# A change to a kernel

A Trainium2 kernel in Tile for eight cores. Each change is traced through the code before it is run; then its result is given, and at the end why.

## The inputs

From the reference program:

~~~python
D_MODEL = 1024
BATCH = 1
SEQ = 256
DEPTH = 2
N_MEM = 256
XA_HEADS = 4
XA_HEAD_DIM = D_MODEL // XA_HEADS
HEAD_DIM = 64
DIL_GROUPS = ((128, 1), (512, 4), (2048, 16))
N_DIL = len(DIL_GROUPS)
HEADS_PER_GROUP = 8
ATT_WIDTH = N_DIL * HEADS_PER_GROUP * HEAD_DIM
ATT_OUT = HEADS_PER_GROUP * HEAD_DIM
SSD_EXPAND = 2
SSD_INNER = SSD_EXPAND * D_MODEL
SSD_HEAD_DIM = 64
SSD_HEADS = SSD_INNER // SSD_HEAD_DIM
SSD_STATE = 128
SSD_GROUPS = 8
SSD_CONV = 4
SSD_CHUNK = 128
SSD_CONV_CH = SSD_INNER + 2 * SSD_GROUPS * SSD_STATE
N_BRANCH = 2
IN_WIDTH = 3 * ATT_WIDTH + SSD_INNER + SSD_CONV_CH + SSD_HEADS + N_BRANCH * D_MODEL
D_FF = 2816
N_SUBNORMS = 8
EPS = 1e-6
kernel_name = "hybrid_dilated_attn_ssd_macaron_trunk"
~~~

The reference program's inputs, by name, type and shape, before any split over the cores:

~~~text
x: bfloat16 [1, 256, 1024]
mem: bfloat16 [1, 256, 1024]
norm_g: bfloat16 [2, 8, 1024]
ffn1_gate: bfloat16 [2, 1024, 2816]
ffn1_up: bfloat16 [2, 1024, 2816]
ffn1_down: bfloat16 [2, 2816, 1024]
w_in: bfloat16 [2, 1024, 12832]
b_gate: bfloat16 [2, 2048]
conv_w: bfloat16 [2, 4, 4096]
conv_b: bfloat16 [2, 4096]
dt_bias: bfloat16 [2, 32]
a_log: bfloat16 [2, 32]
d_skip: bfloat16 [2, 32]
ssd_norm_g: bfloat16 [2, 2048]
w_att_out: bfloat16 [2, 512, 1024]
w_ssd_out: bfloat16 [2, 2048, 1024]
w_o: bfloat16 [2, 1024, 1024]
mem_norm_g: bfloat16 [2, 1024]
xa_wq: bfloat16 [2, 1024, 1024]
xa_wk: bfloat16 [2, 1024, 1024]
xa_wv: bfloat16 [2, 1024, 1024]
xa_wo: bfloat16 [2, 1024, 1024]
ffn2_gate: bfloat16 [2, 1024, 2816]
ffn2_up: bfloat16 [2, 1024, 2816]
ffn2_down: bfloat16 [2, 2816, 1024]
~~~

## The kernel

This version passes the check below. Parts that the changes do not touch are left out, as marked.

~~~python
import numpy as np
import ml_dtypes
import concourse.bass as bass
from concourse import mybir
F32 = mybir.dt.float32
BF = mybir.dt.bfloat16
ALU = mybir.AluOpType
ACT = mybir.ActivationFunctionType
AX = mybir.AxisListType
NEG = -1e30
GROUPS = [list(range(8))]
NLE = "natural_log_exp_and_others"
SILU = "silu_and_others"
def input_shard_spec():
    c8 = ("core_a", "core_b", "hbm")
    c4 = ("core_a", "core_b")
    return {
        "ffn1_gate": (None, None, c8),
        "ffn1_up": (None, None, c8),
        "ffn1_down": (None, c8, None),
        "ffn2_gate": (None, None, c8),
        "ffn2_up": (None, None, c8),
# ... lines 23 to 41 left out
    def add(name, a):
        nonlocal off
        cols[name] = (off, a.shape[1])
        parts.append(a.astype(np.float32))
        off += a.shape[1]
# ... lines 47 to 53 left out
    def amask(q0, nk):
        i = q0 + np.arange(128)[:, None]
        j = np.arange(nk)[None, :]
        d = i - j
        ms = [
            (d >= 0) & (d <= 128),
            (d >= 0) & (d % 4 == 0),
            (d >= 0) & (d % 16 == 0),
        ]
        return np.concatenate([np.where(m, 0.0, NEG) for m in ms], axis=1)
# ... lines 64 to 66 left out
class K:
    def __init__(self, tc, ins, outs):
        self.tc = tc
        self.nc = tc.nc
        self.ins = ins
        self.outs = outs
        self.switch = None
        self.since = []
        self.n_stream = 0
        self.flip = 0
    def act(self, out, in_, func, table=False, **kw):
        i = self.nc.scalar.activation(out, in_, func, **kw)
        if table:
            self.dep(i, self.switch)
            self.since.append(i)
        return i
    def dep(self, a, b):
        if b is None:
            return
        self.tc.add_manual_dep(
            a.ins,
            b.ins.name,
            mybir.DependencyInfo(mybir.DependencyClass.NoSync, mybir.DependencyReason.DATA),
            reason="activation table order",
        )
    def set_table(self, name):
        i = self.nc.scalar.preload_act_table_set(name)
        for s in self.since:
            self.dep(i, s)
        self.dep(i, self.switch)
        self.switch = i
        self.since = []
    def tt(self, out, a, b, op):
        return self.nc.vector.tensor_tensor(out, a, b, op)
    def mm(self, out, lhsT, rhs, start, stop, **kw):
        return self.nc.tensor.matmul(out, lhsT, rhs, start=start, stop=stop, **kw)
    def evac(self, out, in_, eng=None):
        if eng is None:
            eng = self.flip
            self.flip ^= 1
        if eng:
            return self.nc.scalar.copy(out, in_)
        return self.nc.vector.tensor_copy(out, in_)
    def c(self, name):
        o, n = self.cols[name]
        return self.cst[:, o : o + n]
    def psA(self, name):
        return self.pA.tile([128, 512], F32, name=name, tag="A")
    def psS(self, name):
        return self.pS.tile([128, 512], F32, name=name, tag="S")
    def warm(self, ps, n):
        w = self.c("ident").unsqueeze(1).to_broadcast([128, 4, 128])
        for _ in range(n):
            self.nc.tensor.matmul(ps[:, 0:512].rearrange("p (a b) -> p a b", a=4), self.c("ident"), w, start=True, stop=True)
    def qload(self, key, alloc, pieces):
        for i, (cost, fn) in enumerate(pieces):
            self.lq.append((key, cost, alloc if i == 0 else None, fn, i == len(pieces) - 1))
    def pop(self):
# ... lines 125 to 128 left out
        if self.gate is not None:
            self.tc.add_manual_dep(
# ... lines 131 to 138 left out
        return cost
    def pump(self, us, gate=None):
        if gate is not None:
            self.gate = gate
        while self.lq and us > 0:
            us -= self.pop()
    def need(self, key):
        while key not in self.loaded:
            self.pop()
        return self.tiles[key]
    def pieces(self, view, src, n, slow=1.0):
        v = src.rearrange("(k p) f -> p k f", p=128)
        K, F = v.shape[1], v.shape[2]
        out = []
        for k in range(0, K, n):
            m = min(K, k + n)
            def fn(t, k=k, m=m):
                return self.nc.sync.dma_start(out=view(t)[:, k:m, :], in_=v[:, k:m, :])
            out.append((slow * (m - k) * F * 256 / 330e3, fn))
        return out
    def psB(self, name):
        return self.pB.tile([128, 1024], F32, name=name, tag="B")
    def exchange(self, out, in_, **kw):
        tc = self.tc
        self.n_stream += 1
        with tc.collective(
            replica_groups=GROUPS, shared_outs=[out], sems=1, stream=f"x{self.n_stream}"
        ) as cc:
            (rv,) = cc.sems
            inc = cc.remote_dma_broadcast_einops(out, in_, remote_sem=rv, **kw)
            cc.wait_inc(rv, inc, acquire=[out])
    def a2a(self, out, in_):
        self.exchange(out, in_, rearrange="R P S F -> S P R F")
    def halves(self, name, tag):
        return [self.wk.tile([128, 8, 128], BF, name=f"{name}{h}", tag=tag, bufs=4) for h in range(2)]
    def uk(self, uT, k):
        return uT[k // 4][:].rearrange("p r (b t) -> p r b t", t=32)[:, :, k % 4, :]
    def gather(self, out, in_):
        self.exchange(out, in_, repeat="R P F -> S P R F")
    def g(self, l, n):
        return self.G[:, l * 64 + n * 8 : l * 64 + n * 8 + 8].unsqueeze(2).to_broadcast([128, 8, 32])
    def load_params(self, pid):
        nc, ins = self.nc, self.ins
        Q = self.cp.tile([64, 128], BF, name="Q")
# ... lines 183 to 195 left out
        self.dcol = self.cp.tile([128, 2, 2], BF, name="dcol")
# ... lines 197 to 203 left out
        self.dtb = self.cp.tile([128, 2, 4], BF, name="dtb")
        e.dma_start(out=self.dtb[:], in_=ins["dt_bias"][:, :].unsqueeze(0).to_broadcast([128, 2, 4]))
        self.al = self.cp.tile([128, 2, 4], BF, name="al")
        e.dma_start(out=self.al[:], in_=ins["a_log"][:, :].unsqueeze(0).to_broadcast([128, 2, 4]))
        self.Q = Q
    def params2(self):
        nc = self.nc
        ps = self.psS("psP")
        self.mm(ps[:, 0:64], self.Q[:], self.c("ident")[0:64, 0:64], True, True)
        self.PT = self.cp.tile([128, 64], F32, name="PT")
        nc.vector.tensor_copy(self.PT[:], ps[:, 0:64])
        nc.vector.tensor_scalar(self.PT[:, 40:44], self.PT[:, 40:44], 0.5, None, ALU.mult)
        self.dcf = self.cp.tile([128, 2, 2], F32, name="dcf")
        nc.vector.tensor_copy(self.dcf[:], self.dcol[:])
        self.expA = self.cp.tile([128, 2, 4], F32, name="expA")
        self.act(self.expA[:], self.al[:], ACT.Exp, table=True)
    def make_diag(self, l):
        d = self.cp.tile([128, 18, 128], BF, name=f"diag{l}", tag="diag", bufs=1)
        self.diag = d
        cols = [self.PT[:, 8 * t + 4 * l + k : 8 * t + 4 * l + k + 1] for t in range(4) for k in range(4)]
        cols += [self.dcf[:, l, t : t + 1] for t in range(2)]
        def part(lo, hi):
            for i in range(lo, hi):
                if i % 2:
                    self.nc.scalar.mul(d[:, i, :], self.c("ident"), cols[i])
                else:
                    self.nc.vector.tensor_scalar(d[:, i, :], self.c("ident"), cols[i], None, ALU.mult)
        return part
    def q_ffn(self, l, w):
        ins = self.ins
        def view(i):
            return lambda t: t[:, 2816 * i : 2816 * i + 2816].rearrange("p (k f) -> p k f", k=8)
        def down(t):
            return t[:, 5632:8704].rearrange("p (k f) -> p k f", k=3)
        src = ins[f"ffn{w}_down"][l]
        p = self.pieces(view(0), ins[f"ffn{w}_gate"][l], 2) + self.pieces(view(1), ins[f"ffn{w}_up"][l], 2)
        p += self.pieces(lambda t: down(t)[:, 0:2, :], src[0:256, :], 1)
        p.append((0.6, lambda t: self.nc.sync.dma_start(out=down(t)[0:96, 2, :], in_=src[256:352, :])))
        self.qload(f"ffn{w}_{l}", lambda: self.wp.tile([128, 8704], BF, name=f"ffn{w}_{l}", tag="ffn", bufs=2), p)
    def ffn_w(self, l, w):
        t = self.need(f"ffn{w}_{l}")
        r = {nm: t[:, 2816 * i : 2816 * i + 2816].rearrange("p (k f) -> p k f", k=8) for i, nm in enumerate(("gate", "up"))}
        r["down"] = t[:, 5632:8704].rearrange("p (k f) -> p k f", k=3)
        return r
    def w_in(self, l, pid, dst, n, off, stride, m, slow=1.0):
        return self.pieces(
            lambda t: t[:, :, dst : dst + n], self.ins["w_in"][l][:, bass.ds(pid * stride + off, n)], m, slow
        )
    def q_qkv(self, l, pid):
        p = []
        for j in range(3):
            for gi in range(3):
                dst = 1408 + 64 * gi if j == 2 else (1280 + 64 * j if gi == 2 else 1024 + 128 * j + 64 * gi)
                p += self.w_in(l, pid, dst, 64, 1536 * j + 512 * gi, 64, 4, 2.0)
        p += self.w_in(l, pid, 1600, 4, 10752, 4, 8, 4.0)
        self.qload(f"qkv{l}", lambda: self.wp.tile([128, 8, 1604], BF, name=f"win{l}", tag="win", bufs=1), p)
    def q_rest(self, l, pid):
        ins = self.ins
        def alias():
            return self.tiles[f"qkv{l}"]
        p = self.w_in(l, pid, 0, 256, 6656, 256, 2)
        p += self.w_in(l, pid, 256, 128, 8704, 128, 4)
        p += self.w_in(l, pid, 384, 128, 9728, 128, 4)
        p += self.w_in(l, pid, 512, 256, 4608, 256, 2)
        self.qload(f"xz{l}", alias, p)
        if l:
            self.q_xa(l)
        self.qload(
            f"watt{l}", lambda: self.wp.tile([64, 1024], BF, name=f"watt{l}", tag="watt", bufs=1),
            [(0.4, lambda t: self.nc.sync.dma_start(out=t[:], in_=ins["w_att_out"][l]))],
        )
        p = self.w_in(l, pid, 768, 128, 10784, 128, 4)
        p += self.w_in(l, pid, 896, 128, 11808, 128, 4)
        self.qload(f"gt{l}", alias, p)
        self.qload(
            f"wssd{l}", lambda: self.wp.tile([128, 2, 1024], BF, name=f"wssd{l}", tag="wssd", bufs=1),
            self.pieces(lambda t: t[:], ins["w_ssd_out"][l], 1),
        )
    def q_wo(self, l):
        p = []
        for h in range(2):
            p += self.pieces(lambda t, h=h: t[:, :, 512 * h : 512 * h + 512], self.ins["w_o"][l][:, 512 * h : 512 * h + 512], 1)
        self.qload(f"wo{l}", lambda: self.wp.tile([128, 8, 1024], BF, name=f"wo{l}", tag="wo", bufs=1), p)
    def q_xa(self, l):
        def view(i):
            return lambda t: t[:, 2048 * i : 2048 * i + 2048].rearrange("p (k f) -> p k f", k=8)
        names = ("xa_wq", "xa_wk", "xa_wv")
        p = []
        for i, nm in enumerate(names):
# ... lines 293 to 298 left out
        self.qload(f"xa{l}", lambda: self.wp.tile([128, 8192], BF, name=f"xa{l}", tag="ffn", bufs=2), p)
    def xa_w(self, l):
        t = self.need(f"xa{l}")
        ws = {nm: t[:, 2048 * i : 2048 * i + 2048].rearrange("p (k f) -> p k f", k=8) for i, nm in enumerate(("xa_wq", "xa_wk", "xa_wv"))}
        ws["xa_wo"] = t[:, 6144:8192].rearrange("p (k f) -> p k f", k=2)
        return ws
    def scale_wssd(self, l, ws):
        for t in range(2):
            self.nc.vector.tensor_scalar(ws[:, t, :], ws[:, t, :], self.PT[:, 44 + 2 * l + t : 45 + 2 * l + t], None, ALU.mult)
    def load_wo(self, l):
        wo = self.wp.tile([128, 8, 1024], BF, name=f"wo{l}", tag="wo", bufs=1)
        self.ld(wo[:], self.ins["w_o"][l], 1)
        return wo
    def load_xa(self, l):
        X = self.wp.tile([128, 8192], BF, name=f"xa{l}", tag="ffn", bufs=2)
        ws = {}
        for i, nm in enumerate(("xa_wq", "xa_wk", "xa_wv")):
            a = X[:, 2048 * i : 2048 * i + 2048].rearrange("p (k f) -> p k f", k=8)
            self.ld(a, self.ins[nm][l], 2)
            ws[nm] = a
        a = X[:, 6144:8192].rearrange("p (k f) -> p k f", k=2)
        self.ld(a, self.ins["xa_wo"][l], 1)
        ws["xa_wo"] = a
        return ws
    def q_mem(self):
        self.qload(
            "mem", lambda: self.wk.tile([128, 1024], BF, name="mem", tag="fr1"),
            [(0.8, lambda t: self.nc.sync.dma_start(out=t[:], in_=self.ins["mem"][0]))],
        )
    def mem_sq(self):
        self.mem = self.need("mem")
        self.memh = self.wk.tile([128, 1024], BF, name="memh", tag="xpre")
        self.memss = self.cp.tile([128, 1], F32, name="memss")
        self.nc.vector.scalar_tensor_tensor(self.memh[:], self.mem[:], 1.0, self.mem[:], ALU.mult, ALU.mult, accum_out=self.memss[:])
    def mem_norm(self):
        r = self.cp.tile([128, 1], F32, name="memr")
        self.act(r[:], self.memss[:], ACT.Ln, table=True, scale=1.0 / 1024, bias=self.eps[:])
        self.act(r[:], r[:], ACT.Exp, table=True, scale=-0.5)
        self.nc.vector.tensor_scalar(self.memh[:], self.mem[:], r[:], None, ALU.mult)
    def mem_T(self):
        mT = self.cp.tile([128, 8, 128], BF, name="memT")
        f = mT[:].rearrange("p k m -> p (k m)")
        for h in range(2):
            ps = self.psA("psmem")
            for k in range(4):
                self.mm(ps[:, k * 128 : k * 128 + 128], self.memh[:, (4 * h + k) * 128 : (4 * h + k) * 128 + 128], self.c("ident"), True, True)
            self.evac(f[:, 512 * h : 512 * h + 512], ps[:], h)
        self.memT = mT
    def mem_gain(self, l):
        mn = self.wk.tile([128, 8, 128], BF, name="memn", tag="fr1")
        for k in range(8):
            g = self.PT[:, 48 + 8 * l + k : 49 + 8 * l + k]
            if k % 3 == 2:
                self.nc.scalar.mul(mn[:, k, :], self.memT[:, k, :], g)
            else:
                self.nc.vector.tensor_scalar(mn[:, k, :], self.memT[:, k, :], g, None, ALU.mult)
        return mn
    def xa_q(self, ws):
        wqT = self.wk.tile([128, 2, 1024], BF, name="wqT")
        for d in range(2):
            for h in range(2):
                ps = self.psA("pswq")
                for i in range(4):
                    k = 4 * h + i
                    self.mm(ps[:, i * 128 : i * 128 + 128], ws["xa_wq"][:, k, d * 128 : d * 128 + 128], self.c("ident"), True, True)
                self.evac(wqT[:, d, 512 * h : 512 * h + 512], ps[:], h)
        ws["wqT"] = wqT
    def xa_kv(self, ws, mn):
        for i, (nm, sc) in enumerate((("xa_wk", 1.0 / 16), ("xa_wv", 1.0))):
            ps = self.psA("pskv")
            for d in range(2):
                for k in range(8):
                    self.mm(ps[:, d * 128 : d * 128 + 128], ws[nm][:, k, d * 128 : d * 128 + 128], mn[:, k, :], k == 0, k == 7)
            o = self.wk.tile([128, 2, 128], BF, name=f"T{nm}", tag=f"T{nm}")
            of = o[:].rearrange("p a b -> p (a b)")
            if i:
                self.nc.vector.tensor_copy(of, ps[:, 0:256])
            else:
                self.nc.scalar.mul(of, ps[:, 0:256], sc)
            ws["T" + nm] = o
    def xa_mm(self, ws):
        wqT, kT = ws["wqT"], ws["Txa_wk"]
        out = []
        for h in range(2):
            ps = self.psA("psav")
            for i in range(4):
                k = 4 * h + i
                for d in range(2):
                    self.mm(ps[:, i * 128 : i * 128 + 128], wqT[:, d, k * 128 : k * 128 + 128], kT[:, d, :], d == 0, d == 1)
            out.append(ps[:])
        vT, wo = ws["Txa_wv"], ws["xa_wo"]
        ps = self.psB("psvo")
        for f in range(2):
            for d in range(2):
                self.mm(ps[:, f * 512 : f * 512 + 512], vT[:, d, :], wo[:, d, f * 512 : f * 512 + 512], d == 0, d == 1)
            out.append(ps[:, f * 512 : f * 512 + 512])
        ws["ps"] = out
    def xa_send(self, l, ws):
        mine = self.wk.tile([128, 4, 512], BF, name="avm")
        ws["AV"] = []
        for i, e in enumerate((0, 1, 1, 1)):
            self.evac(mine[:, i, :], ws["ps"][i], e)
        ws["mine"] = mine
    def xa_go(self, l, ws, touch):
        mine = ws["mine"]
        if touch:
            self.nc.vector.tensor_copy(mine[:, :, 0:2], mine[:, :, 0:2])
        for i in range(4):
            AV = self.wp.tile([128, 8, 512], BF, name=f"AV{i}_{l}", tag=f"AV{i}", bufs=1)
            self.gather(AV[:], mine[:, i, :])
            ws["AV"].append(AV)
    def rstd(self, src, nwarm=2, then=None):
        sq = self.wk.tile([128, 8, 32], BF, name="nsq", bufs=2)
        self.act(sq[:], src, ACT.Square)
        if then:
            then()
        ms = self.psS("psms")
        self.warm(ms, nwarm)
        for b in range(8):
            self.mm(ms[:, 0:32], self.c("ones1024"), sq[:, b, :], b == 0, b == 7)
        ln = self.wk.tile([128, 32], F32, name="nln", bufs=2)
        self.act(ln[:], ms[:, 0:32], ACT.Ln, table=True, bias=self.eps[:])
        r = self.wk.tile([128, 32], F32, name="nrs", bufs=2)
        self.act(r[:], ln[:], ACT.Exp, table=True, scale=-0.5)
        return r[:].unsqueeze(1).to_broadcast([128, 8, 32])
    def residual(self, y, g):
        t = self.wk.tile([128, 8, 32], F32, name="rt", bufs=1)
        r = self.rstd(y, 2, lambda: self.tt(t[:], y, g, ALU.mult))
        t2 = self.wk.tile([128, 8, 32], F32, name="rt2", bufs=1)
        self.tt(t2[:], t[:], r, ALU.mult)
        hn = self.wk.tile([128, 8, 32], F32, name="h", bufs=2)
        self.tt(hn[:], t2[:], self.h[:], ALU.add)
        self.h = hn
    def prenorm(self, g):
        t = self.wk.tile([128, 8, 32], F32, name="pt", bufs=1)
        r = self.rstd(self.h[:], 4, lambda: self.tt(t[:], self.h[:], g, ALU.mult))
        us = []
        for h in range(2):
            u = self.wk.tile([128, 4, 32], BF, name=f"u{h}", bufs=2)
            self.tt(u[:], t[:, 4 * h : 4 * h + 4, :], r[:, 4 * h : 4 * h + 4, :], ALU.mult)
            us.append(u)
        return us
    def gather_u(self, us):
        uT = []
        for h in range(2):
            x = self.wk.tile([128, 8, 128], BF, name=f"uT{h}", bufs=1)
            self.gather(x[:], us[h][:].rearrange("p b t -> p (b t)"))
            uT.append(x)
        return uT
    def sum_recv(self, rv, nwarm=0, us=0):
        ps = self.psA("pssum")
        self.warm(ps, nwarm)
        for h in range(2):
            for r in range(8):
                m = self.mm(ps[:, h * 128 : h * 128 + 128], self.c("ident"), rv[h][:, r, :], r == 0, r == 7)
                if r == 0 and us and h == 1:
                    self.pump(us, m)
        return ps[:, 0:256].rearrange("p (b t) -> p b t", t=32)
    def start(self):
        nc, ins = self.nc, self.ins
        x = ins["x"][0]
        self.xt = []
        for t in range(2):
            xt = self.wk.tile([128, 1024], BF, name=f"xt{t}", tag=("L", "WT")[t])
            nc.sync.dma_start(out=xt[:], in_=x[128 * t : 128 * t + 128, :])
            self.xt.append(xt)
    def start_x32(self, pid):
        x32 = self.wk.tile([32, 1024], BF, name="x32", tag="wqT")
        self.nc.gpsimd.dma_start(out=x32[:], in_=self.ins["x"][0][bass.ds(pid * 32, 32), :])
        self.x32 = x32
    def start2(self):
        nc, ins = self.nc, self.ins
        xt = self.xt
        ss = self.cp.tile([128, 2], F32, name="xss")
        sb = self.cp.tile([128, 1], F32, name="xsb")
        xn = [self.wk.tile([128, 1024], BF, name=f"xn{t}", tag=("xc", "avm")[t]) for t in range(2)]
        self.act(xn[0][:], xt[0][:], ACT.Square, accum_out=ss[:, 0:1])
        nc.vector.scalar_tensor_tensor(xn[1][:, 0:512], xt[1][:, 0:512], 1.0, xt[1][:, 0:512], ALU.mult, ALU.mult, accum_out=ss[:, 1:2])
        self.act(xn[1][:, 512:1024], xt[1][:, 512:1024], ACT.Square, accum_out=sb[:])
        self.tt(ss[:, 1:2], ss[:, 1:2], sb[:], ALU.add)
        r = self.cp.tile([128, 2], F32, name="xr")
        self.act(r[:], ss[:], ACT.Ln, table=True, scale=1.0 / 1024, bias=self.eps[:])
        self.act(r[:], r[:], ACT.Exp, table=True, scale=-0.5)
        for t in range(2):
            nc.vector.tensor_scalar(xn[t][:], xt[t][:], r[:, t : t + 1], None, ALU.mult)
        ps = self.psS("psG")
        self.mm(ps[:, 0:128], self.NG[:], self.c("ident"), True, True)
        self.G = self.cp.tile([128, 128], F32, name="G")
        nc.vector.tensor_copy(self.G[:], ps[:, 0:128])
        uT = [self.wk.tile([128, 8, 128], BF, name=f"uT{h}", bufs=1) for h in range(2)]
        for b2 in range(4):
            ps = self.psA("psx") if b2 else self.ps0
            for j in range(2):
                b = 2 * b2 + j
                for t in range(2):
                    self.mm(ps[:, j * 256 + t * 128 : j * 256 + t * 128 + 128], xn[t][:, b * 128 : b * 128 + 128], self.c("ident"), True, True)
            for j in range(2):
                b = 2 * b2 + j
                src = ps[:, j * 256 : j * 256 + 256].rearrange("p (r t) -> p r t", t=32)
                gc = self.G[:, b : b + 1]
                if j:
                    nc.scalar.activation(self.uk(uT, b), src, ACT.Copy, scale=gc)
                else:
                    nc.vector.tensor_scalar(self.uk(uT, b), src, gc, None, ALU.mult)
        gv = self.G[:].rearrange("p (l n b) -> p l n b", l=2, n=8)
        nc.vector.tensor_scalar(gv[:, :, 1, :], gv[:, :, 1, :], 0.5, None, ALU.mult)
        nc.vector.tensor_scalar(gv[:, :, 7, :], gv[:, :, 7, :], 0.5, None, ALU.mult)
        return uT
    def start_h(self):
        nc = self.nc
        ps = self.psS("psh")
        for b in range(8):
            self.mm(ps[:, b * 32 : b * 32 + 32], self.x32[:, b * 128 : b * 128 + 128], self.c("ident")[0:32, 0:32], True, True)
        h = self.wk.tile([128, 8, 32], F32, name="h", bufs=2)
        nc.vector.tensor_copy(h[:], ps[:, 0:256].rearrange("p (b t) -> p b t", t=32))
        self.h = h
    def out_evac(self, send, ps, b2):
        sv = send[b2 // 2][:].rearrange("p d (b t) -> p b d t", t=32)
        self.evac(
            sv[:, 2 * (b2 % 2) : 2 * (b2 % 2) + 2, :, :],
            ps[:].rearrange("p (b d t) -> p b d t", b=2, t=32),
            b2 % 2,
        )
    def partial_out(self, name, pairs):
        send = self.halves(name + "s", "send")
        tiles = [self.psA("psd") for _ in range(4)]
        n = len(pairs)
        early = n - 1 if n > 1 else n
        recv = self.halves(name + "r", "recv")
        for rng in ((0, early), (early, n)) if early < n else ((0, n),):
            for b2 in range(4):
                for j in range(2):
                    b = 2 * b2 + j
                    for i in range(*rng):
                        W, y = pairs[i]
                        self.mm(tiles[b2][:, j * 256 : j * 256 + 256], W[:, b * 128 : b * 128 + 128], y, i == 0 and j == 0, i == n - 1, skip_group_check=True)
                if rng[1] == n:
                    self.out_evac(send, tiles[b2], b2)
                    if b2 % 2:
                        self.a2a(recv[b2 // 2][:], send[b2 // 2][:])
        return recv
    def ffn(self, uT, W, us, us2, slot=None, gate_first=False, mid=None):
        hT = self.wk.tile([128, 3, 256], BF, name="hT", tag="Pr1", bufs=1)
        ms = [128, 128, 96]
        pss = [self.psA("psg") for _ in range(3)]
        if not gate_first:
            self.warm(pss[0], 9)
        def proj(t, j, ks=range(8), first=True):
            M = ms[t]
            nm = ("gate", "up")[j]
            for k in ks:
                m = self.mm(
                    pss[t][:M, j * 256 : j * 256 + 256], W[nm][:, k, t * 128 : t * 128 + M], self.uk(uT, k),
                    first and k == 0, k == 7, skip_group_check=True,
                )
                if k == 4 and t == j == 0 and us:
                    self.pump(us, m)
        if gate_first:
            for t in range(3):
                proj(t, 0)
        for t in range(3):
            M = ms[t]
            if gate_first:
                proj(t, 1)
            elif t == 0:
                for ks in (range(4), range(4, 8)):
                    proj(t, 0, ks)
                    proj(t, 1, ks, False)
            else:
                proj(t, 0)
                proj(t, 1)
            s = self.wk.tile([128, 256], BF, name="sil", bufs=2)
            self.act(s[:M, :], pss[t][:M, 0:256], ACT.Silu, table=True)
            self.tt(hT[:M, t, :], s[:M, :], pss[t][:M, 256:512], ALU.mult)
            if mid:
                mid(t)
        self.set_table(NLE)
        rv = self.partial_out("f", [(W["down"][: ms[t], t, :], hT[: ms[t], t, :]) for t in range(3)])
        if slot:
            slot()
            return self.sum_recv(rv, 0, us2)
        return self.sum_recv(rv, 8, us2)
    def mixer(self, l, uT, diag, slots):
        nc = self.nc
        wk = self.wk
        PT = self.PT
        ident = self.c("ident")
        W = self.need(f"qkv{l}")
        def proj(ps, o, col, M, ks=range(8), first=True):
            for k in ks:
                m = self.mm(
                    ps[0:M, o : o + 256], W[:, k, col : col + M], self.uk(uT, k), first and k == 0, k == 7, skip_group_check=True
                )
                if k == 4 and col == 1024:
                    self.pump(slots["us"], m)
        ps = self.psA("psq")
        self.warm(ps, slots.get("warm", 9))
        for ks in (range(4), range(4, 8)):
            proj(ps, 0, 1024, 128, ks)
            proj(ps, 256, 1152, 128, ks, False)
        qk = wk.tile([128, 256], BF, name="qk", bufs=1)
# ... lines 600 to 610 left out
        xb = wk.tile([128, 2, 4], F32, name="xb", bufs=1)
        self.tt(xb[:], pv[:, :, 192:196], self.dtb[:, l, :].unsqueeze(1).to_broadcast([128, 2, 4]), ALU.add)
        ax = wk.tile([128, 2, 4], F32, name="ax", bufs=1)
# ... lines 614 to 616 left out
        v = wk.tile([128, 2, 192], BF, name="v", bufs=1)
        self.evac(v[:], pv[:, :, 0:192], 1)
        dt = wk.tile([128, 2, 4], F32, name="dt", bufs=1)
        nc.vector.scalar_tensor_tensor(dt[:], xb[:], 0.0, ax[:], ALU.max, ALU.add)
        a = wk.tile([128, 2, 4], F32, name="a", bufs=1)
# ... lines 622 to 624 left out
        ah = wk.tile([128, 2, 4], BF, name="ah", bufs=1)
        nc.vector.tensor_copy(ah[:], a[:])
        alo = wk.tile([128, 2, 4], BF, name="alo", bufs=1)
        self.tt(alo[:], a[:], ah[:], ALU.subtract)
        ps = self.psA("psq2")
        proj(ps, 0, 1280, 128)
        qk2 = wk.tile([64, 2, 256], BF, name="qk2", bufs=1)
# ... lines 632 to 638 left out
        for gi in range(3):
# ... lines 640 to 642 left out
        xpre = wk.tile([128, 4, 259], BF, name="xpre", bufs=1)
        nc.gpsimd.memset(xpre[:, :, 0:3], 0.0)
        def xproj(t2):
            ps = self.psA("psx")
            for j in range(2):
                proj(ps, j * 256, (2 * t2 + j) * 128, 128)
            return ps
# ... lines 650 to 652 left out
        for qt, (ps, n) in enumerate(((ps0, 384), (ps1, 768))):
            nm = wk.tile([128, 1], F32, name=f"nm{qt}", bufs=1)
# ... lines 655 to 657 left out
        for qt, (ps, n) in enumerate(((ps0, 384), (ps1, 768))):
            P = wk.tile([128, n], BF, name=f"Pr{qt}", tag=f"Pr{qt}", bufs=1)
            den = wk.tile([128, 1], F32, name=f"den{qt}", bufs=1)
# ... lines 661 to 665 left out
        psd = self.psS("psdec")
        self.mm(psd[:, 0:4], self.c("SL"), ah[:, 0, :], True, False)
        self.mm(psd[:, 0:4], self.c("SL"), alo[:, 0, :], False, True)
        dd = wk.tile([128, 4], F32, name="dd", bufs=1)
        self.act(dd[:], psd[:, 0:4], ACT.Exp, table=True)
        self.tt(dd[:], dd[:], dt[:, 0, :], ALU.mult)
        psn = self.psS("psncs")
        for x in (ah, alo):
            self.mm(psn[:, 0:8], self.c("negU"), x[:].rearrange("p c h -> p (c h)"), x is ah, x is alo)
        ncs = wk.tile([128, 8], F32, name="ncs", bufs=1)
        nc.vector.tensor_copy(ncs[:], psn[:, 0:8])
        L = wk.tile([128, 2, 4, 128], BF, name="L", bufs=1)
        for cc in range(2):
# ... lines 679 to 681 left out
            for h in range(4):
                for x in (ah, alo):
                    self.mm(p3[:, h, :], x[:, cc, h : h + 1].to_broadcast([128, 128]), self.c("U"), False, h == 3 and x is alo)
            for h in range(4):
                self.act(L[:, cc, h, :], p3[:, h, :], ACT.Exp, table=True, bias=ncs[:, 4 * cc + h : 4 * cc + h + 1])
        px = xproj(1)
        self.evac(xpre[:, 2:4, 3:259], px[:, :].rearrange("p (j t) -> p j t", j=2), 0)
        ps = self.psA("pscs")
        for h in range(4):
            for x in (ah, alo):
                self.mm(ps[:, h * 128 : h * 128 + 128], x[:, 1, h : h + 1].to_broadcast([128, 128]), self.c("U"), x is ah, x is alo)
        ecs = wk.tile([128, 4, 128], BF, name="ecs", bufs=1)
        self.act(ecs[:].rearrange("p h t -> p (h t)"), ps[:], ACT.Exp, table=True)
        self.set_table(SILU)
        PTs = []
        for qt, n in enumerate((384, 768)):
            P = Ps[qt]
            T = wk.tile([128, n], BF, name=f"PTr{qt}", bufs=1)
# ... lines 700 to 709 left out
        gt = wk.tile([128, 2, 256], BF, name="gt", bufs=1)
        for j in range(2):
            self.act(gt[:, j, :], psg[:, j * 256 : j * 256 + 256], ACT.Tanh, table=True, scale=0.5, bias=PT[:, 40 + 2 * j + l : 41 + 2 * j + l])
        xc = wk.tile([128, 4, 256], BF, name="xc", bufs=1)
# ... lines 714 to 722 left out
        watt = self.need(f"watt{l}")
        wssd = self.need(f"wssd{l}")
        self.scale_wssd(l, wssd)
        gsend = wk.tile([128, 8, 64], BF, name="gsend", bufs=1)
# ... lines 727 to 731 left out
        grecv = wk.tile([128, 8, 64], BF, name="grecv", bufs=1)
        self.a2a(grecv[:], gsend[:])
        psa = self.psS("psatt")
        for gi in range(3):
            self.mm(psa[0:64, 0:128], v[:, 0, gi * 64 : gi * 64 + 64], PTs[0][:, gi * 128 : gi * 128 + 128], gi == 0, gi == 2)
        for gi in range(3):
# ... lines 738 to 743 left out
        ya = wk.tile([64, 256], BF, name="ya", bufs=1)
        nc.vector.tensor_copy(ya[:], psa[0:64, 0:256])
        pst = self.psA("pst")
        for cc in range(2):
# ... lines 748 to 751 left out
        for cc in range(2):
            self.mm(psb[:, 128 + cc * 128 : 256 + cc * 128], xc[:, 2, cc * 128 : cc * 128 + 128], xc[:, 3, cc * 128 : cc * 128 + 128], True, True)
        bcb = wk.tile([128, 3, 128], BF, name="bcb", bufs=1)
        nc.scalar.copy(bcb[:].rearrange("p a b -> p (a b)"), psb[:, 0:384])
        xdd = wk.tile([128, 256], BF, name="xdd", bufs=1)
# ... lines 757 to 762 left out
        xdt = wk.tile([128, 2, 256], BF, name="xdt", bufs=1)
        self.tt(
            xdt[:].rearrange("p c (h d) -> p (c h) d", h=4),
            pst[:].rearrange("p (c h d) -> p (c h) d", c=2, h=4),
            dt[:].rearrange("p c h -> p (c h)").unsqueeze(2).to_broadcast([128, 8, 64]),
            ALU.mult,
        )
        slots["late"]()
        arecv = self.partial_out("a", [(watt, ya[:])])
        WT = wk.tile([128, 2, 4, 128], BF, name="WT", bufs=1)
        for cc in range(2):
            self.tt(WT[:, cc], L[:, cc], bcb[:, 1 + cc, :].unsqueeze(1).to_broadcast([128, 4, 128]), ALU.mult)
        Cd = wk.tile([128, 4, 128], BF, name="Cd", bufs=1)
        self.tt(Cd[:], ecs[:], xc[:, 3, 128:256].unsqueeze(1).to_broadcast([128, 4, 128]), ALU.mult)
        psz = self.psA("psz")
        for j in range(2):
            proj(psz, j * 256, 512 + j * 128, 128)
        z = wk.tile([128, 512], BF, name="z", bufs=1)
# ... lines 781 to 784 left out
        st = wk.tile([128, 256], BF, name="st", bufs=1)
        nc.vector.tensor_copy(st[:], pss[:, 0:256])
        psy = [self.psA("psy") for _ in range(2)]
        for cc in range(2):
            for t in range(2):
                self.mm(psy[cc][:, t * 128 : t * 128 + 128], diag[:, 16 + t, :], xc[:, t, cc * 128 : cc * 128 + 128], t == 0, False, skip_group_check=True)
            for h in range(4):
                p0 = (h % 2) * 64
                o = psy[cc][p0 : p0 + 64, (h // 2) * 128 : (h // 2) * 128 + 128]
                self.mm(o, xdt[:, cc, h * 64 : h * 64 + 64], WT[:, cc, h, :], False, cc == 0, skip_group_check=True)
                if cc == 1:
                    self.mm(o, st[:, h * 64 : h * 64 + 64], Cd[:, h, :], False, True, skip_group_check=True)
        z3 = z[:].rearrange("p (t s) -> p t s", t=2)
        yzs, ysqs, yns = [], [], []
        for cc in range(2):
            yz = wk.tile([128, 2, 128], F32, name="yz", bufs=2)
            self.tt(yz[:], psy[cc][:, 0:256].rearrange("p (t s) -> p t s", t=2), z3[:, :, cc * 128 : cc * 128 + 128], ALU.mult)
            ysq = wk.tile([128, 2, 128], BF, name="ysq", bufs=2)
            self.act(ysq[:], yz[:], ACT.Square)
            yzs.append(yz)
            ysqs.append(ysq)
        for cc in range(2):
            psn = self.psS("psn")
            if cc == 0:
                self.warm(psn, 1)
            for t in range(2):
                self.mm(psn[:, 0:128], self.c("ones256"), ysqs[cc][:, t, :], t == 0, t == 1)
            rs = wk.tile([128, 128], F32, name="yrs", bufs=2)
            self.act(rs[:], psn[:, 0:128], ACT.Ln, table=True, bias=self.eps[:])
            self.act(rs[:], rs[:], ACT.Exp, table=True, scale=-0.5)
            yn = wk.tile([128, 2, 128], BF, name="yn", bufs=2)
            self.tt(yn[:], yzs[cc][:], rs[:].unsqueeze(1).to_broadcast([128, 2, 128]), ALU.mult)
            yns.append(yn)
        ssend = self.halves("ss", "send")
        srecv = self.halves("sr", "recv")
        for cc in range(2):
            for half in range(2):
                ps = self.psA("pso")
                if cc == half == 0:
                    self.warm(ps, 3)
                for i in range(4):
                    b = half * 4 + i
                    for t in range(2):
                        self.mm(ps[:, i * 128 : i * 128 + 128], wssd[:, t, b * 128 : b * 128 + 128], yns[cc][:, t, :], t == 0, t == 1)
                self.evac(
                    ssend[half][:].rearrange("p d (b t) -> p b d t", t=32)[:, :, cc * 4 : cc * 4 + 4, :],
                    ps[:].rearrange("p (b d t) -> p b d t", b=4, t=32),
                    1 - half,
# ... lines 833 to 837 left out
        m1 = wk.tile([128, 8, 32], F32, name="m1", bufs=1)
# ... lines 839 to 841 left out
        m2 = wk.tile([128, 8, 32], F32, name="m2", bufs=1)
        self.tt(m2[:], sb, gv[:, 1], ALU.mult)
        mg = wk.tile([128, 8, 32], BF, name="mg", bufs=1)
        self.tt(mg[:], m1[:], m2[:], ALU.add)
        return self.shard_mm(8, lambda k, j: mg[:, k, :], lambda k, j: wo[:, k, :].rearrange("p (h j f) -> p h j f", h=2, j=4)[:, :, j, :])
    def shard_mm(self, n, lhs, rhs):
        ps = self.psS("pssh")
        for k in range(n):
            for j in range(4):
                self.mm(ps[32 * j : 32 * j + 32, 0:256], lhs(k, j), rhs(k, j), k == 0, k == n - 1, tile_position=(0, 32 * j))
        return self.unshard(ps)
    def unshard(self, ps):
        o = self.wk.tile([128, 256], BF, name="sho", bufs=2)
        self.evac(o[:], ps[:, 0:256], 1)
        pt = self.psA("pssht")
        for h in range(2):
            self.mm(pt[:, h * 128 : h * 128 + 128], o[:, h * 128 : h * 128 + 128], self.c("ident"), True, True)
        return pt[:, 0:256].rearrange("p (b t) -> p b t", t=32)
    def cross(self, u, AV):
        nc, wk = self.nc, self.wk
        ps = self.psS("psxs")
        self.warm(ps, 1)
        for k in range(8):
            A = AV[k // 4][:].rearrange("p r (k m) -> p r k m", k=4)
            for j in range(4):
                self.mm(ps[32 * j : 32 * j + 32, 0:256], u[k // 4][:, k % 4, :], A[:, 2 * j : 2 * j + 2, k % 4, :], k == 0, k == 7, tile_position=(0, 32 * j))
        nm = wk.tile([128, 1], F32, name="xnm", bufs=1)
        nc.vector.tensor_reduce(nm[:], ps[:, 0:256], AX.X, ALU.max, negate=True)
        P = wk.tile([128, 256], BF, name="xP", bufs=1)
        den = wk.tile([128, 1], F32, name="xden", bufs=1)
# ... lines 872 to 878 left out
        T = wk.tile([128, 256], BF, name="xT", bufs=1)
        self.evac(T[:], pt[:, 0:256], 1)
        VO = [a[:].rearrange("p r (j f) -> p r j f", j=4) for a in AV[2:4]]
        ps = self.psS("pssh")
# ... lines 883 to 888 left out
    def finish(self):
        nc = self.nc
        hb = self.wk.tile([128, 8, 32], BF, name="hb", bufs=1)
        nc.vector.tensor_copy(hb[:], self.h[:])
        ps = self.psS("psfin")
# ... lines 894 to 897 left out
        for h in range(2):
            t = self.wk.tile([128, 128], BF, name=f"fino{h}", bufs=1)
            nc.vector.tensor_copy(t[:], ps[:, 128 * h : 128 * h + 128])
            o.append(t)
        dst = self.outs[0][0].rearrange("(r t) (j f) -> j t r f", t=32, j=4)
# ... lines 903 to 909 left out
    def run(self):
# ... lines 911 to 914 left out
        ET = mybir.EngineType
# ... lines 916 to 922 left out
        ):
            pidg = nc.gpsimd.partition_id()
            pid = nc.sync.partition_id()
            with tc.manual_schedule(engines={ET.PE, ET.Activation, ET.DVE, ET.SP}):
                self.lq, self.tiles, self.loaded, self.gate = [], {}, set(), None
                self.set_table(NLE)
                wt = self.wk.tile([128, 512], BF, name="wt", tag="asum")
# ... lines 930 to 934 left out
                self.cst = self.cp.tile([128, ncol], BF, name="cst")
                nc.sync.dma_start(out=self.cst[:, 0:128], in_=tab[:, 0:128])
                self.NG = self.cp.tile([128, 128], BF, name="NG")
                nc.sync.dma_start(out=self.NG[:], in_=self.ins["norm_g"].rearrange("l n (b p) -> (l n b) p", p=128))
                self.eps = self.cp.tile([128, 1], F32, name="eps")
                nc.vector.memset(self.eps[:], 1e-6)
                self.kz = self.cp.tile([128, 2, 256], BF, name="kz")
# ... lines 942 to 952 left out
                self.q_ffn(1, 1)
                self.q_qkv(1, pid)
                self.q_rest(1, pid)
                self.q_wo(1)
                self.q_ffn(1, 2)
                W1 = self.ffn_w(0, 1)
                uT = self.start2()
                self.set_table(SILU)
                self.pump(6.0)
                for l in range(2):
                    T = {}
                    def mid(t):
                        if l == 0:
                            if t == 1:
                                self.mem_sq()
                            return
                        if t == 0:
                            T["diag"] = self.make_diag(1)
                            T["diag"](0, 6)
                        if t == 1:
                            T["diag"](6, 12)
                    def s1():
                        if l == 0:
                            self.mem_norm()
                            self.start_h()
                            self.params2()
                            self.mem_T()
                            T["mn"] = self.mem_gain(0)
                            T["diag"] = self.make_diag(0)
                        else:
                            T["mn"] = self.mem_gain(1)
                            T["xa"] = self.xa_w(1)
                            self.xa_q(T["xa"])
                            self.xa_kv(T["xa"], T["mn"])
                            T["diag"](12, 18)
                    def early():
                        self.xa_send(l, T["xa"])
                        if l:
                            self.xa_go(1, T["xa"], False)
                    def late():
                        if l == 0:
                            self.xa_go(0, T["xa"], True)
                    y = self.ffn(uT, W1, 0 if l == 0 else 6.5, 2.5, s1, l == 0, mid)
                    self.residual(y, self.g(l, 1))
                    u = self.prenorm(self.g(l, 2))
                    uT = self.gather_u(u)
                    if l == 0:
                        T["diag"](0, 18)
                        T["xa"] = self.xa_w(0)
                        self.xa_q(T["xa"])
                        self.xa_kv(T["xa"], T["mn"])
                    self.xa_mm(T["xa"])
                    slots = {"late": late, "early": early, "us": 20.0, "us2": 12.0, "warm": (3, 3)[l]}
                    y = self.mixer(l, uT, self.diag, slots)
                    self.residual(y, self.g(l, 3))
                    u = self.prenorm(self.g(l, 4))
                    y = self.cross(u, T["xa"]["AV"])
                    self.residual(y, self.g(l, 5))
                    u = self.prenorm(self.g(l, 6))
                    uT = self.gather_u(u)
                    self.set_table(SILU)
                    y = self.ffn(uT, self.ffn_w(l, 2), 6.5, 2.5)
# ... lines 1015 to 1021 left out
def kernel(tc, ins, outs):
    K(tc, ins, outs).run()
~~~

## The check

Each version is built for the chip and then run in the instruction-level simulator with its race detector on. The run must end, and the outputs must be finite and agree with the reference within bounds. A version can fail by a data race, a semaphore race, a deadlock, NaN or inf, wrong values, a read of memory that it has not written, or a refusal by the build. The simulator fills memory that was never written with NaN and refuses most reads of bytes that still belong to an earlier tile. Tile gives a tile its slot at its first write; tiles of one tag take their slots in the order in which the code first writes them, while other ready work may be reordered; a deadlock over slots is found when the kernel is built.

## Change 1, to the kernel above

~~~diff
--- before.py
+++ after.py
@@ -254,7 +254,7 @@
         for j in range(3):
             for gi in range(3):
                 dst = 1408 + 64 * gi if j == 2 else (1280 + 64 * j if gi == 2 else 1024 + 128 * j + 64 * gi)
-                p += self.w_in(l, pid, dst, 64, 1536 * j + 512 * gi, 64, 4, 2.0)
+                p += self.w_in(l, pid, dst, 64, 1536 * j + 512 * gi, 64, 8, 2.0)
         p += self.w_in(l, pid, 1600, 4, 10752, 4, 8, 4.0)
         self.qload(f"qkv{l}", lambda: self.wp.tile([128, 8, 1604], BF, name=f"win{l}", tag="win", bufs=1), p)
     def q_rest(self, l, pid):
@@ -342,13 +342,13 @@
             ps = self.psA("psmem")
             for k in range(4):
                 self.mm(ps[:, k * 128 : k * 128 + 128], self.memh[:, (4 * h + k) * 128 : (4 * h + k) * 128 + 128], self.c("ident"), True, True)
-            self.evac(f[:, 512 * h : 512 * h + 512], ps[:], h)
+            self.evac(f[:, 512 * h : 512 * h + 512], ps[:], 1)
         self.memT = mT
     def mem_gain(self, l):
         mn = self.wk.tile([128, 8, 128], BF, name="memn", tag="fr1")
         for k in range(8):
             g = self.PT[:, 48 + 8 * l + k : 49 + 8 * l + k]
-            if k % 3 == 2:
+            if l and k % 3 == 2:
                 self.nc.scalar.mul(mn[:, k, :], self.memT[:, k, :], g)
             else:
                 self.nc.vector.tensor_scalar(mn[:, k, :], self.memT[:, k, :], g, None, ALU.mult)
@@ -364,11 +364,11 @@
                 self.evac(wqT[:, d, 512 * h : 512 * h + 512], ps[:], h)
         ws["wqT"] = wqT
     def xa_kv(self, ws, mn):
+        self.xa_kv_mm(ws, mn)
+        self.xa_kv_ev(ws)
+    def xa_kv_ev(self, ws):
         for i, (nm, sc) in enumerate((("xa_wk", 1.0 / 16), ("xa_wv", 1.0))):
-            ps = self.psA("pskv")
-            for d in range(2):
-                for k in range(8):
-                    self.mm(ps[:, d * 128 : d * 128 + 128], ws[nm][:, k, d * 128 : d * 128 + 128], mn[:, k, :], k == 0, k == 7)
+            ps = ws["pskv"][i]
             o = self.wk.tile([128, 2, 128], BF, name=f"T{nm}", tag=f"T{nm}")
             of = o[:].rearrange("p a b -> p (a b)")
             if i:
@@ -376,6 +376,14 @@
             else:
                 self.nc.scalar.mul(of, ps[:, 0:256], sc)
             ws["T" + nm] = o
+    def xa_kv_mm(self, ws, mn):
+        ws["pskv"] = []
+        for i, (nm, sc) in enumerate((("xa_wk", 1.0 / 16), ("xa_wv", 1.0))):
+            ps = self.psA("pskv")
+            for d in range(2):
+                for k in range(8):
+                    self.mm(ps[:, d * 128 : d * 128 + 128], ws[nm][:, k, d * 128 : d * 128 + 128], mn[:, k, :], k == 0, k == 7)
+            ws["pskv"].append(ps)
     def xa_mm(self, ws):
         wqT, kT = ws["wqT"], ws["Txa_wk"]
         out = []
@@ -407,11 +415,13 @@
             AV = self.wp.tile([128, 8, 512], BF, name=f"AV{i}_{l}", tag=f"AV{i}", bufs=1)
             self.gather(AV[:], mine[:, i, :])
             ws["AV"].append(AV)
-    def rstd(self, src, nwarm=2, then=None):
+    def rstd(self, src, nwarm=2, then=None, fill=None):
         sq = self.wk.tile([128, 8, 32], BF, name="nsq", bufs=2)
         self.act(sq[:], src, ACT.Square)
         if then:
             then()
+        if fill:
+            fill()
         ms = self.psS("psms")
         self.warm(ms, nwarm)
         for b in range(8):
@@ -429,9 +439,9 @@
         hn = self.wk.tile([128, 8, 32], F32, name="h", bufs=2)
         self.tt(hn[:], t2[:], self.h[:], ALU.add)
         self.h = hn
-    def prenorm(self, g):
+    def prenorm(self, g, fill=None):
         t = self.wk.tile([128, 8, 32], F32, name="pt", bufs=1)
-        r = self.rstd(self.h[:], 4, lambda: self.tt(t[:], self.h[:], g, ALU.mult))
+        r = self.rstd(self.h[:], 0 if fill else 4, lambda: self.tt(t[:], self.h[:], g, ALU.mult), fill)
         us = []
         for h in range(2):
             u = self.wk.tile([128, 4, 32], BF, name=f"u{h}", bufs=2)
@@ -463,7 +473,7 @@
             nc.sync.dma_start(out=xt[:], in_=x[128 * t : 128 * t + 128, :])
             self.xt.append(xt)
     def start_x32(self, pid):
-        x32 = self.wk.tile([32, 1024], BF, name="x32", tag="wqT")
+        x32 = self.wk.tile([32, 1024], BF, name="x32", tag="L")
         self.nc.gpsimd.dma_start(out=x32[:], in_=self.ins["x"][0][bass.ds(pid * 32, 32), :])
         self.x32 = x32
     def start2(self):
@@ -590,7 +600,7 @@
                     ps[0:M, o : o + 256], W[:, k, col : col + M], self.uk(uT, k), first and k == 0, k == 7, skip_group_check=True
                 )
                 if k == 4 and col == 1024:
-                    self.pump(slots["us"], m)
+                    self.pump(slots["us"], m if l else None)
         ps = self.psA("psq")
         self.warm(ps, slots.get("warm", 9))
         for ks in (range(4), range(4, 8)):
@@ -686,6 +696,7 @@
                 self.act(L[:, cc, h, :], p3[:, h, :], ACT.Exp, table=True, bias=ncs[:, 4 * cc + h : 4 * cc + h + 1])
         px = xproj(1)
         self.evac(xpre[:, 2:4, 3:259], px[:, :].rearrange("p (j t) -> p j t", j=2), 0)
+        slots["late"]()
         ps = self.psA("pscs")
         for h in range(4):
             for x in (ah, alo):
@@ -767,8 +778,6 @@
             dt[:].rearrange("p c h -> p (c h)").unsqueeze(2).to_broadcast([128, 8, 64]),
             ALU.mult,
         )
-        slots["late"]()
-        arecv = self.partial_out("a", [(watt, ya[:])])
         WT = wk.tile([128, 2, 4, 128], BF, name="WT", bufs=1)
         for cc in range(2):
             self.tt(WT[:, cc], L[:, cc], bcb[:, 1 + cc, :].unsqueeze(1).to_broadcast([128, 4, 128]), ALU.mult)
@@ -795,33 +804,47 @@
                 if cc == 1:
                     self.mm(o, st[:, h * 64 : h * 64 + 64], Cd[:, h, :], False, True, skip_group_check=True)
         z3 = z[:].rearrange("p (t s) -> p t s", t=2)
-        yzs, ysqs, yns = [], [], []
+        yzs, ysqs, yns, rss = [], [], [], []
         for cc in range(2):
             yz = wk.tile([128, 2, 128], F32, name="yz", bufs=2)
             self.tt(yz[:], psy[cc][:, 0:256].rearrange("p (t s) -> p t s", t=2), z3[:, :, cc * 128 : cc * 128 + 128], ALU.mult)
             ysq = wk.tile([128, 2, 128], BF, name="ysq", bufs=2)
-            self.act(ysq[:], yz[:], ACT.Square)
+            if cc:
+                self.act(ysq[:], yz[:], ACT.Square)
+            else:
+                self.tt(ysq[:], yz[:], yz[:], ALU.mult)
             yzs.append(yz)
             ysqs.append(ysq)
+        asend = self.halves("as", "send")
+        arecv = self.halves("ar", "recv")
+        psd = [self.psA("psd") for _ in range(4)]
+        def att_mm(b2):
+            for j in range(2):
+                b = 2 * b2 + j
+                self.mm(psd[b2][:, j * 256 : j * 256 + 256], watt[:, b * 128 : b * 128 + 128], ya[:], True, True)
+        for b2 in range(2):
+            att_mm(b2)
         for cc in range(2):
             psn = self.psS("psn")
-            if cc == 0:
-                self.warm(psn, 1)
             for t in range(2):
                 self.mm(psn[:, 0:128], self.c("ones256"), ysqs[cc][:, t, :], t == 0, t == 1)
             rs = wk.tile([128, 128], F32, name="yrs", bufs=2)
             self.act(rs[:], psn[:, 0:128], ACT.Ln, table=True, bias=self.eps[:])
             self.act(rs[:], rs[:], ACT.Exp, table=True, scale=-0.5)
+            self.out_evac(asend, psd[2 * cc], 2 * cc)
             yn = wk.tile([128, 2, 128], BF, name="yn", bufs=2)
             self.tt(yn[:], yzs[cc][:], rs[:].unsqueeze(1).to_broadcast([128, 2, 128]), ALU.mult)
             yns.append(yn)
+            if cc == 0:
+                for b2 in range(2, 4):
+                    att_mm(b2)
+            self.out_evac(asend, psd[2 * cc + 1], 2 * cc + 1)
+            self.a2a(arecv[cc][:], asend[cc][:])
         ssend = self.halves("ss", "send")
         srecv = self.halves("sr", "recv")
         for cc in range(2):
             for half in range(2):
                 ps = self.psA("pso")
-                if cc == half == 0:
-                    self.warm(ps, 3)
                 for i in range(4):
                     b = half * 4 + i
                     for t in range(2):
@@ -958,7 +981,7 @@
                 W1 = self.ffn_w(0, 1)
                 uT = self.start2()
                 self.set_table(SILU)
-                self.pump(6.0)
+                self.pump(8.0)
                 for l in range(2):
                     T = {}
                     def mid(t):
@@ -973,12 +996,13 @@
                             T["diag"](6, 12)
                     def s1():
                         if l == 0:
+                            T["xa"] = self.xa_w(0)
                             self.mem_norm()
+                            self.xa_q(T["xa"])
+                            self.mem_T()
                             self.start_h()
                             self.params2()
-                            self.mem_T()
                             T["mn"] = self.mem_gain(0)
-                            T["diag"] = self.make_diag(0)
                         else:
                             T["mn"] = self.mem_gain(1)
                             T["xa"] = self.xa_w(1)
@@ -992,17 +1016,15 @@
                     def late():
                         if l == 0:
                             self.xa_go(0, T["xa"], True)
-                    y = self.ffn(uT, W1, 0 if l == 0 else 6.5, 2.5, s1, l == 0, mid)
+                    y = self.ffn(uT, W1, 0 if l == 0 else 6.5, 4.0, s1, l == 0, mid)
                     self.residual(y, self.g(l, 1))
-                    u = self.prenorm(self.g(l, 2))
+                    u = self.prenorm(self.g(l, 2), (lambda: self.xa_kv_mm(T["xa"], T["mn"])) if l == 0 else None)
                     uT = self.gather_u(u)
                     if l == 0:
-                        T["diag"](0, 18)
-                        T["xa"] = self.xa_w(0)
-                        self.xa_q(T["xa"])
-                        self.xa_kv(T["xa"], T["mn"])
+                        self.xa_kv_ev(T["xa"])
+                        self.make_diag(0)(0, 18)
                     self.xa_mm(T["xa"])
-                    slots = {"late": late, "early": early, "us": 20.0, "us2": 12.0, "warm": (3, 3)[l]}
+                    slots = {"late": late, "early": early, "us": (12.0, 20.0)[l], "us2": 12.0, "warm": (3, 3)[l]}
                     y = self.mixer(l, uT, self.diag, slots)
                     self.residual(y, self.g(l, 3))
                     u = self.prenorm(self.g(l, 4))
~~~

### Trace

1. Hunks in order.
 - `q_qkv`: `w_in(..., 64, 4, 2.0)` becomes `8`; one load per 64-column block.
 - `mem_T`, `mem_gain`: engine of the copies (ACT for both halves; DVE only at l=0).
 - `xa_kv`: split into `xa_kv_mm` (two tag-A tiles in `ws["pskv"]`) and `xa_kv_ev`.
 - `rstd`, `prenorm`: new `fill`; it replaces 4 warm matmuls.
 - `start_x32`: tag `wqT` to `L`.
 - `proj`: no gate at l=0.
 - Mixer: `late` moved up before `pscs`; attention output projection moved after `yz`, written out with tag-A `psd`, tags `send` and `recv`; the `cc == 0` `ysq` on DVE; two warms removed.
 - `run`: `pump` sizes, `s1` order, `xa_w(0)` and `xa_q` earlier, `make_diag(0)` later.

2. `q_qkv`. `pieces` runs `range(0, 8, 8)`: k=0, m=8, so one DMA writes `[128, 8, 64]` where two wrote `[128, 4, 64]`. Rows 0 to 7 are still covered. Shapes agree with `view(t)[:, 0:8, :]`. About 1024 runs of 128 bytes is far below the 65,535 descriptors per engine. The last-piece flag sits on the dt piece as before. Closed.

3. `mem_T` and `mem_gain`. ACT copies `psmem` twice into disjoint halves of `memT`. `mem_gain(0)` has DVE read SBUF `memT` with a `[128,1]` scalar from `PT`. Both are legal operands. `PT` is written in `params2`, which still precedes `mem_gain(0)`; `mem_T` needs only `memh` from `mem_norm`, which still precedes it.

4. Does `x32` under tag `L` collide? The tag carries `xt0` (2048 bytes per partition), `x32` (2048) and the mixer's `L` (2·4·128·2 = 2048), so the slot does not grow. With one slot, `x32` waits for the last reader of `xt0`, which is `tensor_scalar(xn[0][:], xt[0][:], r...)` in `start2`. That needs only `xt`, `eps` and the activations on ACT and DVE, none fed by the Pool DMA of `x32`. `x32` is read by the `start_h` matmuls inside `s1`, before the mixer writes `L`. So `xt0`, `x32`, `L` is acyclic provided `start()` precedes `start_x32()`. Those calls lie in left-out lines of `run`. The reverse order would make `xt0` wait for `start_h`, which comes after `start2`: a cycle. This stays the open point.

5. Why could `wqT` not stay? `xa_q` now runs before `start_h`, and writing `wqT` over an `x32` still to be read later on PE would block. With the tags apart, `wqT` is written in `s1` and read by `xa_mm` after `gather_u`; no other printed tile takes that tag between.

6. `xa_w(0)` in `s1`. `need("xa0")` pops the queue until loaded. Tag `ffn` has two slots: `ffn1_0` and `xa0` fill them. The third `ffn` tile waits for `ffn1_0`, whose last readers are the down matmuls in `partial_out("f", ...)`, already issued before `slot()`. The queue order for layer 0 and the body of `pop` are left out. Does a smaller pump leave a load missing? Every printed reader goes through `need`, which pops the rest, and `wp` tags with one buffer are fresh at layer 0. `pump(us, None)` skips the gate assignment and pops anyway.

7. `xa_kv_mm` in `fill`. At l=0 it runs in `prenorm` after `residual`, whose reads of `pssum` on ACT and DVE are earlier in order. It writes `pskv` 0 and 1, columns 0 to 255, eight accumulating matmuls per 128-column region, each region finished before the next begins, so the second start clears bits only and disturbs no open sum. `mn` (tag `fr1`) is written in `s1`, after `mem` was read in `mem_norm`. `xa_kv_ev` empties both before `xa_mm` takes two more tag-A tiles. `warm(ms, 0)` does nothing; `psms` begins with `b == 0`. At l=1 `xa_kv` calls both parts in turn.

8. `make_diag(0)(0, 18)`. It sets `self.diag` and fills all 18 blocks before `self.mixer(l, uT, self.diag, slots)`; `PT` and `dcf` come from `params2`. At l=1 `mid` uses the `T["diag"]` set in its own `t == 0` trip.

9. `late` moved up. `xa_go` reads `ws["mine"]`, set by `xa_send` in `slots["early"]`. The `early` call is left out. `xa_mm` holds two tag-A tiles and `psvo` (two banks of tag B) until `xa_send`. The 768-column score tile `ps1` is too wide for a 512-column tile, so it too wants tag B; it is read well above the new `late`. If tag B has one buffer, `early` must precede the last read of `ps1`. The pool's count is left out. The touch copies `mine[:, :, 0:2]` onto itself on DVE, and the gathers read `mine` after it; values do not change. AV tiles are first users of their tags.

10. Attention projection. Old code used `start = (j == 0)`; new uses `True, True` for j=0 and j=1. The Trainium skill's PSUM page says first_mm clears bits, not data, and the j=0 region takes no further matmul, so columns 0 to 255 survive. `ya` and `watt` are unchanged since written.

11. Tag-A slots, taking four, the least that the old `partial_out` needs. At that point `psy[0]`, `psy[1]` hold two; `psd[0]`, `psd[1]` take slots of earlier tiles read before `yz`. Then DVE reads both `psy` in the `yz` loop. PE: `psn` for cc=0, then `psd[2]`, `psd[3]` into the `psy` slots, then `psn` for cc=1, then `pso`, which reuses `psd[0]`. DVE: evac `psd[0]`, `yn`, evac `psd[2]`, `yn`. ACT: Ln, Exp, evac `psd[1]`, Ln, Exp, evac `psd[3]`. Each wait points to something earlier in order; no cycle.

12. `out_evac(asend, psd[2 * cc], 2 * cc)`: cc=0 sends tiles 0 and 1 to `asend[0]`, cc=1 tiles 2 and 3 to `asend[1]`, matching `b2 // 2`. Each `a2a` follows its two copies, and the completed semaphores order the reads. `send` and `recv` have four buffers: `as` and `ar` first, then `ss` and `sr`, the old sequence. `arecv` keeps its name for the left-out sums. The new name `psd` replaces the decay tile, read already into `dd`.

13. `ysq` on DVE has two equal SBUF inputs starting at partition 0, so no quadrant difference, and bf16 output to SBUF. The removed warms wrote only regions restarted by `t == 0`.

14. No certain fault stands. The riskiest accesses are `x32` in tag `L`, closed by the `start2` reads of `xt0` if the loads are called in the natural order, and the early `xa_go`, closed by `xa_send` if `early` stands before the score tiles. A pass is expected; a slot deadlock is the main alternative.

Verdict before the run: it passes the check (chance of passing: 82 in 100).

### Result

The version passed the check.

## Why change 1 passed

A near version deadlocked:

~~~text
concourse.bass_interp.DeadlockException: Deadlock detected!
Tile xpre_762 (needed by I-763, InstMemset from kernel.py::654) is waiting for a slot of tag 'xpre' (without tag= or offset=, a tile's tag is its name) of pool 'wk' (bufs=1); all of that tag's slots are held by memh_304.
Tile wqT_369 (needed by I-381, InstTensorCopy from kernel.py::108) is waiting for a slot of tag 'wqT' (without tag= or offset=, a tile's tag is its name) of pool 'wk' (bufs=1); all of that tag's slots are held by x32_168.
[cut]
~~~

From that version to this one:

~~~diff
--- before.py
+++ after.py
@@ -474,5 +474,5 @@
             self.xt.append(xt)
     def start_x32(self, pid):
-        x32 = self.wk.tile([32, 1024], BF, name="x32", tag="wqT")
+        x32 = self.wk.tile([32, 1024], BF, name="x32", tag="L")
         self.nc.gpsimd.dma_start(out=x32[:], in_=self.ins["x"][0][bass.ds(pid * 32, 32), :])
         self.x32 = x32
~~~

At layer 0, `s1` now runs `self.xa_q(T["xa"])` before `self.mem_T()` and `self.start_h()`, so `wqT` is first written before the `start_h` matmuls have read `x32`. The line that keeps this right is `tag="L"` on `x32`.

The near version differs only there, with `tag="wqT"`. Its message names the pair: `wqT_369`, needed by the `InstTensorCopy` I-381, waits for the slot held by `x32_168`.

The printed code likely closes the cycle as follows. `xa_q` fills four tag-A tiles, whose evacuations wait for `wqT`. `mem_T` needs two more, six in all. PSUM has eight banks (Trainium skill); a tag-B tile takes two and a tag-S tile one, so tag A has at most five. PE stops in `mem_T`, ahead of the matmuls that would release `x32`. `memh_304` then stays held, since `mem_T` reads it, and `xpre_762` waits behind it.

Under `L` the uses come in the order `xt0`, `x32`, `L`. `start2` reads `xt0` without needing `x32`, and the mixer writes `L` after `start_h`. In the kernel before the change, `tag="wqT"` was safe because `xa_q` ran after `s1`. The deciding rule, that a tile waits for its tag's slot, comes from the message.

On a chip. No chip run of this version is shown, and a pass in the simulator leaves that open.

The trace in hindsight. Steps 4 and 5 decided it: `x32` must leave `wqT`, and under `L` its waits point backwards. Step 5 said the old tag "would block", which the near run confirms, though it did not show why PE cannot reach `start_h`.

Step 13 is false in "wrote only regions restarted by `t == 0`": `warm(psn, 1)` wrote 512 columns and the `ones256` matmuls restart 128. The other 384 are not read there, since the `Ln` reads `psn[:, 0:128]`.

Step 6 goes too far in "Every printed reader goes through `need`": `xproj` and the `psz` projection read columns 0 to 767 of `W`, which are loaded under the key `xz{l}`, and no printed line calls `need` for that key.

Step 4 (order of `start` and `start_x32`), step 6 (`pop`, the queue order) and step 9 (place of `early`, buffers of tag B) rested on left-out lines. The pass settles that none of these deadlocks in this version.

To carry over. When a helper's call is moved ahead of another, check every tag of its tiles for a tile whose last reader now comes later on an engine kept in program order, and count whether the PSUM slots in between let that reader be reached.
